# A change to a kernel

A Trainium2 kernel in Tile. Each change is traced through the code before it is run; then its result is given, and at the end why.

## The reference

~~~python
import jax, jax.numpy as jnp
from jax import lax
import numpy as np
D_MODEL = 1024
BATCH = 1
SEQ = 512
DEPTH = 1
POOL_WIDTH = D_MODEL // 2
POOL_GROUPS = 4
POOL_GROUP_WIDTH = POOL_WIDTH // POOL_GROUPS
POOL_WINDOWS = (2, 4, 8, 16)
CONV_WIDTH = D_MODEL // 2
CONV_KERNEL = 31
N_BRANCHES = 2
IN_WIDTH = POOL_WIDTH + 2 * CONV_WIDTH + N_BRANCHES * D_MODEL
PEER_HEADS = 8
PEER_KEY_DIM = 256
PEER_HALF_DIM = PEER_KEY_DIM // 2
N_KEYS = 128
N_EXPERTS = N_KEYS * N_KEYS
PEER_TOPK_HALF = 16
PEER_TOPK = 16
PEER_CHUNK = 128
N_MOD = 6
EPS = 1e-6
kernel_name = "hybrid_pool_conformer_peer_adaln"
def rmsnorm(x, g):
    xf = x.astype(jnp.float32)
    y = xf * lax.rsqrt(jnp.mean(xf * xf, axis=-1, keepdims=True) + EPS)
    return (y * g.astype(jnp.float32)).astype(x.dtype)
def layernorm(x, g, b):
    xf = x.astype(jnp.float32)
    mu = jnp.mean(xf, axis=-1, keepdims=True)
    var = jnp.mean(jnp.square(xf - mu), axis=-1, keepdims=True)
    y = (xf - mu) * lax.rsqrt(var + EPS)
    return (y * g.astype(jnp.float32) + b.astype(jnp.float32)).astype(x.dtype)
def causal_window_mean(xg, w):
    s = xg.shape[1]
    xf = xg.astype(jnp.float32)
    cs = jnp.cumsum(xf, axis=1)
    shifted = jnp.pad(cs, ((0, 0), (w, 0), (0, 0)))[:, :s]
    count = jnp.minimum(jnp.arange(1, s + 1), w).astype(jnp.float32)[None, :, None]
    return ((cs - shifted) / count).astype(xg.dtype)
def pool_branch(p, pool_w, pool_scale, pool_up):
    b, s, _ = p.shape
    pooled = jnp.concatenate(
        [causal_window_mean(p[..., i * POOL_GROUP_WIDTH:(i + 1) * POOL_GROUP_WIDTH], w)
         for i, w in enumerate(POOL_WINDOWS)], axis=-1)
    mixed = (pooled - p).reshape(b, s, POOL_GROUPS, POOL_GROUP_WIDTH)
    mixed = jnp.einsum('bsgc,gcd->bsgd', mixed, pool_w).reshape(b, s, POOL_WIDTH)
    return (mixed * pool_scale) @ pool_up
def conformer_branch(a, dw_kernel, dw_bias, ln_g, ln_b, conv_out):
    glu = a[..., :CONV_WIDTH] * jax.nn.sigmoid(a[..., CONV_WIDTH:])
    y = lax.conv_general_dilated(
        glu, dw_kernel[:, None, :].astype(glu.dtype), window_strides=(1,),
        padding=[(CONV_KERNEL - 1, 0)], dimension_numbers=('NWC', 'WIO', 'NWC'),
        feature_group_count=CONV_WIDTH) + dw_bias
    y = layernorm(y, ln_g, ln_b)
    y = y * jax.nn.sigmoid(y)
    return y @ conv_out
def peer(h, w_query, keys_1, keys_2, expert_u, expert_v):
    b, s, d = h.shape
    flat = h.reshape(b * s // PEER_CHUNK, PEER_CHUNK, d)
    def chunk_fn(hc):
        q = (hc @ w_query).reshape(PEER_CHUNK, PEER_HEADS, PEER_KEY_DIM)
        s1 = jnp.einsum('chk,nk->chn', q[..., :PEER_HALF_DIM], keys_1)
        s2 = jnp.einsum('chk,nk->chn', q[..., PEER_HALF_DIM:], keys_2)
        v1, i1 = lax.top_k(s1, PEER_TOPK_HALF)
        v2, i2 = lax.top_k(s2, PEER_TOPK_HALF)
        cand = (v1[..., :, None] + v2[..., None, :]).reshape(PEER_CHUNK, PEER_HEADS, -1)
        cand_idx = (i1[..., :, None] * N_KEYS + i2[..., None, :]).reshape(PEER_CHUNK, PEER_HEADS, -1)
        top_s, pos = lax.top_k(cand, PEER_TOPK)
        experts = jnp.take_along_axis(cand_idx, pos, axis=-1)
        gate = jax.nn.softmax(top_s.astype(jnp.float32), axis=-1).astype(hc.dtype)
        u = jnp.take(expert_u, experts, axis=0)
        act = jax.nn.gelu(jnp.einsum('chkd,cd->chk', u, hc))
        v = jnp.take(expert_v, experts, axis=0)
        return jnp.einsum('chk,chkd->cd', gate * act, v)
    return lax.map(chunk_fn, flat).reshape(b, s, d)
def setup_inputs(seed: int = 0) -> dict:
    key = jax.random.key(seed)
    ks = jax.random.split(key, 24)
    def nrm(k, shape, scale):
        return jax.random.normal(k, shape, jnp.float32) * scale
    def gain(k, shape):
        return 1.0 + 0.05 * jax.random.normal(k, shape, jnp.float32)
    L = DEPTH
    return {
        "x": nrm(ks[0], (BATCH, SEQ, D_MODEL), 1.0),
        "c": nrm(ks[1], (BATCH, D_MODEL), 1.0),
        "ada_w": nrm(ks[2], (L, D_MODEL, N_MOD * D_MODEL), 0.5 * D_MODEL ** -0.5),
        "ada_b": nrm(ks[3], (L, N_MOD * D_MODEL), 0.01),
        "norm1_g": gain(ks[4], (L, D_MODEL)),
        "w_in": nrm(ks[5], (L, D_MODEL, IN_WIDTH), D_MODEL ** -0.5),
        "b_in": nrm(ks[6], (L, IN_WIDTH), 0.01),
        "pool_w": nrm(ks[7], (L, POOL_GROUPS, POOL_GROUP_WIDTH, POOL_GROUP_WIDTH), POOL_GROUP_WIDTH ** -0.5),
        "pool_scale": gain(ks[8], (L, POOL_WIDTH)),
        "pool_up": nrm(ks[9], (L, POOL_WIDTH, D_MODEL), POOL_WIDTH ** -0.5),
        "dw_kernel": nrm(ks[10], (L, CONV_KERNEL, CONV_WIDTH), CONV_KERNEL ** -0.5),
        "dw_bias": nrm(ks[11], (L, CONV_WIDTH), 0.01),
        "conv_ln_g": gain(ks[12], (L, CONV_WIDTH)),
        "conv_ln_b": nrm(ks[13], (L, CONV_WIDTH), 0.01),
        "conv_out": nrm(ks[14], (L, CONV_WIDTH, D_MODEL), CONV_WIDTH ** -0.5),
        "w_out": nrm(ks[15], (L, D_MODEL, D_MODEL), D_MODEL ** -0.5),
        "norm2_g": gain(ks[16], (L, D_MODEL)),
        "w_query": nrm(ks[17], (L, D_MODEL, PEER_HEADS * PEER_KEY_DIM), D_MODEL ** -0.5),
        "sub_keys_1": nrm(ks[18], (L, N_KEYS, PEER_HALF_DIM), PEER_HALF_DIM ** -0.5),
        "sub_keys_2": nrm(ks[19], (L, N_KEYS, PEER_HALF_DIM), PEER_HALF_DIM ** -0.5),
        "expert_u": nrm(ks[20], (L, N_EXPERTS, D_MODEL), D_MODEL ** -0.5),
        "expert_v": nrm(ks[21], (L, N_EXPERTS, D_MODEL), PEER_HEADS ** -0.5),
        "final_g": gain(ks[22], (D_MODEL,)),
    }
def reference(x, c, ada_w, ada_b, norm1_g, w_in, b_in, pool_w, pool_scale, pool_up,
              dw_kernel, dw_bias, conv_ln_g, conv_ln_b, conv_out, w_out, norm2_g,
              w_query, sub_keys_1, sub_keys_2, expert_u, expert_v, final_g):
    c_act = jax.nn.silu(c)
    for l in range(DEPTH):
        mod = c_act @ ada_w[l] + ada_b[l]
        shift1, scale1, gate1, shift2, scale2, gate2 = [
            m[:, None, :] for m in jnp.split(mod, N_MOD, axis=-1)]
        h = rmsnorm(x, norm1_g[l]) * (1.0 + scale1) + shift1
        proj = h @ w_in[l] + b_in[l]
        p = proj[..., :POOL_WIDTH]
        a = proj[..., POOL_WIDTH:POOL_WIDTH + 2 * CONV_WIDTH]
        g = proj[..., POOL_WIDTH + 2 * CONV_WIDTH:]
        y_pool = pool_branch(p, pool_w[l], pool_scale[l], pool_up[l])
        y_conv = conformer_branch(a, dw_kernel[l], dw_bias[l], conv_ln_g[l], conv_ln_b[l], conv_out[l])
        merged = jax.nn.sigmoid(g[..., :D_MODEL]) * y_pool + jax.nn.sigmoid(g[..., D_MODEL:]) * y_conv
        x = x + gate1 * (merged @ w_out[l])
        h2 = rmsnorm(x, norm2_g[l]) * (1.0 + scale2) + shift2
        x = x + gate2 * peer(h2, w_query[l], sub_keys_1[l], sub_keys_2[l], expert_u[l], expert_v[l])
    return rmsnorm(x, final_g)
_drawn_inputs = setup_inputs
def setup_inputs(seed=0):
    import zlib
    import numpy as np
    out = dict(_drawn_inputs(seed))
    spreads = {}
    factors = {'ada_b': 5.793,
     'norm1_g': 4.995,
     'b_in': 32.221,
     'pool_scale': 6.507,
     'dw_bias': 53.14,
     'conv_ln_g': 48.409,
     'conv_ln_b': 64.0,
     'norm2_g': 22.096}
    for name, (base, spread) in spreads.items():
        noise = np.random.default_rng([zlib.crc32(name.encode()), seed]).standard_normal(out[name].shape)
        drawn = base * np.exp(spread * noise) if base else spread * noise
        out[name] = __import__('jax').numpy.asarray(drawn.astype(out[name].dtype))
    for name, factor in factors.items():
        out[name] = (out[name] * factor).astype(out[name].dtype)
    return out
~~~

## The kernel

This version passes the check below. Parts that the changes do not touch are left out, as marked.

~~~python
from contextlib import ExitStack
import concourse.bass as bass
import concourse.tile as tile
from concourse import mybir
from concourse.masks import make_identity
F32 = mybir.dt.float32
F16 = mybir.dt.float16
I32 = mybir.dt.int32
U32 = mybir.dt.uint32
AF = mybir.ActivationFunctionType
OP = mybir.AluOpType
AX = mybir.AxisListType
PSUM = bass.MemoryType.PSUM
P = 128
T = 512
D = 1024
NDC = D // P
NH = 8
TOPK = 16
HK = NH * TOPK
NB = 128
NA = T - NB
NTILE = 128
KCONV = 31
EPS = 1e-6
WS = 256.0
IWS = 1.0 / WS
VS = 64.0
GS = 4096.0
TG = 8
TST = 16
NS = 49
LAG, SPEND, DB, HOLD, VX = 3, 1.1, 3, 4, 1
LASTN = 3
TV = 4
SW = 0.9
WSP = 0.5
BU, BV = 2.75, 0.9
STAIR = [TOPK // (a + 1) for a in range(TOPK)]
NCAND = sum(STAIR)
STARTS = [sum(STAIR[:a]) for a in range(TOPK)]
COLS = {}
_n = 0
for _name, _w in (("c", 8), ("ada_b", 48), ("norm1_g", 8), ("norm2_g", 8), ("b_in", 28),
                  ("pool_scale", 4), ("dw_bias", 4), ("conv_ln_g", 4), ("conv_ln_b", 4),
                  ("dw_kernel", 4 * KCONV)):
    COLS[_name] = (_n, _w)
    _n += _w
NCOLS = _n
def body(tc, xt, cols, c_row, ada_t, win, pool_w, pup, cvo, wout, wq, keys, ut, un, vn, fg, out, dbg=None):
    nc = tc.nc
    V, A, G, PE, SP = nc.vector, nc.scalar, nc.gpsimd, nc.tensor, nc.sync
    es = ExitStack()
    const = es.enter_context(tc.tile_pool(name="const", bufs=1))
    stream = es.enter_context(tc.tile_pool(name="stream", bufs=1))
    dram = es.enter_context(tc.tile_pool(name="dram", bufs=1, space=bass.MemoryType.DRAM))
    ps_s = es.enter_context(tc.tile_pool(name="ps_s", bufs=2, space=PSUM))
    es.enter_context(tc.manual_schedule())
    def dump(name, ap):
        if dbg is not None and name in dbg:
            SP.dma_start(dbg[name], ap)
    def bc_row(ap, n):
        return bass.AP(tensor=ap.tensor, offset=ap.offset, ap=[[0, P], [1, n]])
    colt = const.tile([P, NCOLS], F32, name="colt")
    SP.dma_start(colt, cols)
    def col(name):
        o, w = COLS[name]
        return colt[:, o:o + w]
    ident = const.tile([P, P], F32, name="ident")
    make_identity(nc, ident)
    identh = const.tile([P, P], F16, name="identh")
    V.tensor_copy(identh, ident)
    ones_d = const.tile([P, P], F32, name="ones_d")
    V.memset(ones_d, 1.0 / D)
    ones_c = const.tile([P, P], F32, name="ones_c")
    V.memset(ones_c, 1.0 / 512)
    eps = const.tile([P, 1], F32, name="eps")
    V.memset(eps, EPS)
    keyt = const.tile([P, 2, P], F32, name="keyt")
    h2hi = const.tile([P, NDC, T], F16, name="h2hi")
    h2lo = const.tile([P, NDC, T], F16, name="h2lo")
    h2b = const.tile([P, D], F32, name="h2b")
    gate2 = const.tile([P, D], F32, name="gate2")
    x1d = dram.tile([T // P, P, D], F32, name="x1d")
    wd = dram.tile([NA // TST, P, P, TST], F32, name="wd")
    def load_unit(src, bufs=4, pool=None):
        f = (pool or stream).tile([P, 1024], F32, name="unit_f", tag="f32", bufs=bufs)
        SP.dma_start(f, src)
        return f
    def split_unit(f, scale, bufs=4, pool=None):
        pool = pool or stream
        hi = pool.tile([P, 1024], F16, name="unit_hi", tag="hi", bufs=bufs)
        lo = pool.tile([P, 1024], F16, name="unit_lo", tag="lo", bufs=bufs)
        A.activation(hi, f, AF.Copy, scale=scale)
        V.scalar_tensor_tensor(lo, f, scale, hi, op0=OP.mult, op1=OP.subtract)
        return hi, lo
# ... lines 97 to 99 left out
    loaded, halves, used = {}, {}, [0]
    def run_ahead(n, nl=4, ns=3):
        for j in range(n, min(n + nl, len(units))):
            if j not in loaded:
                loaded[j] = load_unit(units[j])
        for j in range(n, min(n + ns, len(units))):
            if j not in halves:
                halves[j] = split_unit(loaded[j], WS)
    def next_unit():
        n = used[0]
        used[0] += 1
        run_ahead(n)
        return halves.pop(n)
    fill = []
    def spend(us, width=1):
        k = 0
        while us > 0 and fill:
            g = fill[k % min(width, len(fill))]
            try:
                us -= next(g)
                k += 1
            except StopIteration:
                fill.remove(g)
        return us
    def mm3(o, a, b, start, stop):
        PE.matmul(o, a[0], b[0], start=start, stop=False)
        PE.matmul(o, a[0], b[1], start=False, stop=False)
        PE.matmul(o, a[1], b[0], start=False, stop=stop)
    xs_ = ExitStack()
    xp = xs_.enter_context(tc.tile_pool(name="xp", bufs=1, side="right"))
    x_t = xp.tile([P, NDC, T], F32, name="x_t")
    fs = ExitStack()
    front = fs.enter_context(tc.tile_pool(name="front", bufs=1))
    psf = fs.enter_context(tc.tile_pool(name="psf", bufs=1, space=PSUM))
    def ps():
        return psf.tile([P, 512], F32, name="mm", tag="mm", bufs=4)
    def dense(rhs, p=None):
        hi, lo = next_unit()
        p = ps()
        for k in range(NDC):
            s = slice(k * P, (k + 1) * P)
            mm3(p, (hi[:, s], lo[:, s]), (rhs[0][:, k], rhs[1][:, k]), k == 0, k == NDC - 1)
        return p
    crow = front.tile([P, D], F32, name="crow")
    SP.dma_start(crow, bc_row(c_row, D))
    for k in range(NDC):
        SP.dma_start(x_t[:, k], xt[:, k])
    A.activation(crow, crow, AF.Silu)
    mods = [const.tile([P, NDC], F32, name=f"mod{b}") for b in range(6)]
    sig = front.tile([P, 16, T], F32, name="sig")
    pn1 = psf.tile([P, 512], F32, name="ssq", tag="st", bufs=2)
    for k in range(NDC):
        sq = front.tile([P, 512], F32, name="sq", tag="sql", bufs=4)
        A.activation(sq, x_t[:, k], AF.Square)
        PE.matmul(pn1, ones_d, sq, start=(k == 0), stop=(k == NDC - 1))
    rstd = front.tile([P, 512], F32, name="rstd")
    A.activation(rstd, pn1, AF.Sqrt, bias=eps)
    shift1, a1 = mods[0], mods[1]
    for u in range(2 * NDC):
        f = load_unit(ada_t[u])
        b, j = divmod(u, NDC)
        V.scalar_tensor_tensor(f, f, 1.0, crow, op0=OP.mult, op1=OP.mult, accum_out=mods[b][:, j:j + 1])
        if u == 7:
            V.tensor_tensor(shift1, shift1, col("ada_b")[:, 0:8], op=OP.add)
            V.reciprocal(rstd, rstd)
        if u >= 8:
            V.tensor_tensor(sig[:, u - 8], x_t[:, u - 8], rstd, op=OP.mult)
    V.tensor_tensor(a1, a1, col("ada_b")[:, 8:16], op=OP.add)
    V.scalar_tensor_tensor(a1, a1, 1.0, col("norm1_g"), op0=OP.add, op1=OP.mult)
    run_ahead(0, ns=0)
    def modulate(acol, scol, hi, lo, n):
        for k in range(NDC + 1):
            if k < NDC:
                A.activation(hi[:, k], sig[:, k], AF.Identity, scale=acol[:, k:k + 1], bias=scol[:, k:k + 1])
                V.tensor_scalar(sig[:, k], sig[:, k], acol[:, k:k + 1], scol[:, k:k + 1], op0=OP.mult, op1=OP.add)
            if k:
                V.tensor_tensor(lo[:, k - 1], sig[:, k - 1], hi[:, k - 1], op=OP.subtract)
            if k in (1, 4):
                run_ahead(n, nl=1 + k // 4, ns=1 + k // 4)
    hhi = front.tile([P, NDC, T], F16, name="hhi")
    hlo = front.tile([P, NDC, T], F16, name="hlo")
    modulate(a1, shift1, hhi, hlo, 0)
    dump("hhi", hhi)
    bin_ = col("b_in")
    yc = front.tile([P, 4, T], F32, name="yc")
    dwk = front.tile([P, 4 * KCONV], F32, name="dwk")
    V.tensor_scalar(dwk, col("dw_kernel"), IWS, None, op0=OP.mult)
    bws = front.tile([P, 4], F32, name="bws")
    V.tensor_scalar(bws, bin_[:, 4:8], WS, None, op0=OP.mult)
    PADC = KCONV - 1
    pw = front.tile([P, 4, P], F32, name="pw")
    SP.dma_start(pw, pool_w)
    SP.dma_start(keyt, keys)
    rec = front.tile([P, 4, 16], F32, name="rec")
    for q in range(4):
        for i in range(16):
            G.memset(rec[:, q, i:i + 1], 1.0 / min(i + 1, 2 << q))
    mxhi = front.tile([P, 4, T], F16, name="mxhi")
    mxlo = front.tile([P, 4, T], F16, name="mxlo")
    ychi = front.tile([P, 4, T], F16, name="ychi")
    yclo = front.tile([P, 4, T], F16, name="yclo")
    def conv(q, g):
        y = yc[:, q]
        V.tensor_scalar(y, g[:, 0:T], dwk[:, q * KCONV:q * KCONV + 1], col("dw_bias")[:, q:q + 1],
                        op0=OP.mult, op1=OP.add)
        yield 0.6
        for i in range(1, KCONV):
            V.scalar_tensor_tensor(y, g[:, i:i + T], dwk[:, q * KCONV + i:q * KCONV + i + 1], y,
                                   op0=OP.mult, op1=OP.add)
            yield 0.68
    def windows(q, p):
        pt = front.tile([P, 16 + T], F32, name="pt", bufs=2)
        G.memset(pt[:, :16], 0.0)
        A.activation(pt[:, 16:], p, AF.Identity, scale=IWS, bias=bin_[:, q:q + 1])
        cur, step = pt, 1
        while step < (2 << q):
            nx = front.tile([P, 16 + T], F32, name="win%d" % step, tag="pwa" if step in (1, 4) else "pwb", bufs=1)
            if 4 * step <= (2 << q):
                G.memset(nx[:, :16], 0.0)
            G.tensor_tensor(nx[:, 16:], cur[:, 16:], cur[:, 16 - step:16 - step + T], op=OP.add)
            cur, step = nx, 2 * step
        return cur, pt
    def pooled(q, cur, pt):
        df = front.tile([P, T], F32, name="df", tag="df", bufs=2)
        V.scalar_tensor_tensor(df, cur[:, 16:], 0.5 / (1 << q), pt[:, 16:], op0=OP.mult, op1=OP.subtract)
        V.tensor_tensor(df[:, :16], cur[:, 16:32], rec[:, q], op=OP.mult)
        V.tensor_tensor(df[:, :16], df[:, :16], pt[:, 16:32], op=OP.subtract)
        return df
    def pool_map(q, df):
        pm = ps()
        PE.matmul(pm, pw[:, q], df, start=True, stop=True)
        A.activation(mxhi[:, q], pm, AF.Copy, scale=col("pool_scale")[:, q:q + 1])
        V.scalar_tensor_tensor(mxlo[:, q], pm, col("pool_scale")[:, q:q + 1], mxhi[:, q],
                               op0=OP.mult, op1=OP.subtract)
    nada = [2 * NDC]
    adaf = []
    def ada_load():
        if nada[0] < 6 * NDC:
            f = front.tile([P, D], F32, name="ada_f", tag="ada_f", bufs=3)
            SP.dma_start(f, ada_t[nada[0]])
            adaf.append((nada[0], f))
            nada[0] += 1
    def ada_step():
        if adaf:
            u, f = adaf.pop(0)
            b, j = divmod(u, NDC)
            G.tensor_tensor(f, f, crow, op=OP.mult)
            A.activation(f, f, AF.Copy, accum_out=mods[b][:, j:j + 1])
            if j == NDC - 1:
                G.tensor_tensor(mods[b], mods[b], col("ada_b")[:, b * 8:(b + 1) * 8], op=OP.add)
    lnorm = {}
    def ln_mean():
        pmu = psf.tile([P, 512], F32, name="mu", tag="st", bufs=2)
        for q in range(4):
            PE.matmul(pmu, ones_c, yc[:, q], start=(q == 0), stop=(q == 3))
        for q in range(4):
            V.tensor_tensor(yc[:, q], yc[:, q], pmu, op=OP.subtract)
        lnorm["sq"] = []
        for q in range(4):
            sq = front.tile([P, 512], F32, name="sql", tag="sql", bufs=4)
            A.activation(sq, yc[:, q], AF.Square)
            lnorm["sq"].append(sq)
    def ln_var():
        pv = psf.tile([P, 512], F32, name="var", tag="st", bufs=2)
        for q in range(4):
            PE.matmul(pv, ones_c, lnorm["sq"][q], start=(q == 0), stop=(q == 3))
        lnorm["r"] = front.tile([P, 512], F32, name="rstdc", tag="rstd")
        A.activation(lnorm["r"], pv, AF.Sqrt, bias=eps)
        V.reciprocal(lnorm["r"], lnorm["r"])
        for q in range(4):
            V.tensor_tensor(yc[:, q], yc[:, q], lnorm["r"], op=OP.mult)
        for q in range(4):
            A.activation(yc[:, q], yc[:, q], AF.Silu, scale=col("conv_ln_g")[:, q:q + 1],
                         bias=col("conv_ln_b")[:, q:q + 1])
            A.activation(ychi[:, q], yc[:, q], AF.Copy)
            V.tensor_tensor(yclo[:, q], yc[:, q], ychi[:, q], op=OP.subtract)
    at = {}
    def after(n, f, *a):
        at.setdefault(n, []).append((f, a))
    gated, wins, dfs = {}, {}, {}
    ada_load()
    def do_df(q):
        dfs[q] = pooled(q, *wins[q])
    def do_map(q):
        pool_map(q, dfs[q])
    for n, j in enumerate(order):
        budget = 3.9
        p = dense((hhi, hlo))
        if 8 <= j < 12:
            sg = gated[j - 8] = front.tile([P, T], F32, name="sg", bufs=2)
            A.activation(sg, p, AF.Sigmoid, scale=IWS, bias=bin_[:, j:j + 1])
        elif 4 <= j < 8:
            g = front.tile([P, PADC + T], F32, name="glu", bufs=4)
            G.memset(g[:, :PADC], 0.0)
            V.scalar_tensor_tensor(g[:, PADC:], p, bws[:, j - 4:j - 3], gated[j - 4], op0=OP.add, op1=OP.mult)
            fill.append(conv(j - 4, g))
            budget -= 0.7
        elif j < 4:
            wins[j] = windows(j, p)
            after(n + 2, do_df, j)
            after(n + 4, do_map, j)
        else:
            A.activation(sig[:, j - 12], p, AF.Sigmoid, scale=IWS, bias=bin_[:, j:j + 1])
        for f, a in at.get(n, []):
            f(*a)
# ... lines 305 to 307 left out
        spend(budget, 2)
        if not fill and n > 12 and "c" not in lnorm:
            lnorm["c"] = n
            after(n + 2, ln_mean)
            after(n + 4, ln_var)
# ... lines 313 to 318 left out
    def half(rhs):
        hi, lo = next_unit()
        r = []
        for jj in range(2):
            p = ps()
            for k in range(4):
                s = slice(k * 256 + jj * P, k * 256 + (jj + 1) * P)
                mm3(p, (hi[:, s], lo[:, s]), (rhs[0][:, k], rhs[1][:, k]), k == 0, k == 3)
            r.append(p)
        return r
    for u in range(4):
        for jj, p in enumerate(half((mxhi, mxlo))):
            j = 2 * u + jj
            V.scalar_tensor_tensor(sig[:, j], p, IWS, sig[:, j], op0=OP.mult, op1=OP.mult)
        for f, a in at.get(nu + u, []):
            f(*a)
        ada_step()
        ada_load()
    mghi, mglo = hhi, hlo
    for u in range(4):
        for jj, p in enumerate(half((ychi, yclo))):
            j = 2 * u + jj
            m = front.tile([P, T], F32, name="m", tag="sql", bufs=4)
            V.scalar_tensor_tensor(m, p, IWS, sig[:, 8 + j], op0=OP.mult, op1=OP.mult)
            G.tensor_tensor(m, m, sig[:, j], op=OP.add)
            A.activation(mghi[:, j], m, AF.Copy)
            V.tensor_tensor(mglo[:, j], m, mghi[:, j], op=OP.subtract)
        ada_step()
        ada_load()
    while adaf or nada[0] < 6 * NDC:
        ada_step()
        ada_load()
    gate1, shift2, a2 = mods[2], mods[3], mods[4]
    V.tensor_scalar(gate1, gate1, IWS, None, op0=OP.mult)
    V.scalar_tensor_tensor(a2, a2, 1.0, col("norm2_g"), op0=OP.add, op1=OP.mult)
    pn2 = psf.tile([P, 512], F32, name="ssq2", tag="st", bufs=2)
    sqs = {}
    for j in range(NDC + 1):
        if j < NDC:
            p = dense((mghi, mglo))
            V.scalar_tensor_tensor(x_t[:, j], p, gate1[:, j:j + 1], x_t[:, j], op0=OP.mult, op1=OP.add)
            sqs[j] = front.tile([P, 512], F32, name="sq2", tag="sql", bufs=4)
            A.activation(sqs[j], x_t[:, j], AF.Square)
        if j:
            PE.matmul(pn2, ones_d, sqs[j - 1], start=(j == 1), stop=(j == NDC))
    dump("x1t", x_t)
    rstd2 = front.tile([P, 512], F32, name="rstd2", tag="rstd")
    A.activation(rstd2, pn2, AF.Sqrt, bias=eps)
    V.reciprocal(rstd2, rstd2)
    for k in range(NDC):
        V.tensor_tensor(sig[:, k], x_t[:, k], rstd2, op=OP.mult)
    modulate(a2, shift2, h2hi, h2lo, used[0])
    fs.close()
    ring = es.enter_context(tc.tile_pool(name="ring", bufs=1, reuse_waits="tile"))
    bsel = es.enter_context(tc.tile_pool(name="bsel", bufs=1, reuse_waits="tile"))
    eidx = bsel.tile([P, HK], I32, name="eidx")
    bgate = bsel.tile([P, HK], F32, name="bgate")
    pre = bsel.tile([P, HK], F32, name="pre")
    rs = ExitStack()
    sel = rs.enter_context(tc.tile_pool(name="sel", bufs=1, reuse_waits="tile"))
    psr = rs.enter_context(tc.tile_pool(name="psr", bufs=1, space=PSUM))
    S = {}
    cur = {}
    def u_steps(n):
        while n > 0:
            if not cur:
                cur.update(i=len(S), k=0, w=next_unit(), p=ps_s.tile([P, NA], F32, name="s_ps", tag="s_ps", bufs=2))
            k = cur["k"]
            hi, lo = cur["w"]
            s = slice(k * P, (k + 1) * P)
            mm3(cur["p"], (hi[:, s], lo[:, s]), (h2hi[:, k, NB:], h2lo[:, k, NB:]), k == 0, k == NDC - 1)
            cur["k"] += 1
            n -= 1
            if cur["k"] == NDC:
                sg = ring.tile([P, NA], F32, name="s_sb", tag="s_sb", bufs=NS)
                A.activation(sg, cur["p"], AF.Gelu_apprx_tanh, scale=IWS)
                S[cur["i"]] = sg
                cur.clear()
    i16 = sel.tile([P, TOPK, NH], F16, name="i16")
    for j in range(TOPK):
        G.memset(i16[:, j], float(j))
    i128 = sel.tile([P, P, TG], F16, name="i128")
    G.iota(i128, pattern=[[1, P], [0, TG]], base=0, channel_multiplier=0,
           allow_small_or_imprecise_dtypes=True)
    vals = [[sel.tile([P, NH, TOPK], F32, name=f"v{t}{s}") for s in range(2)] for t in range(4)]
    idxs = [[sel.tile([P, NH, TOPK], U32, name=f"i{t}{s}") for s in range(2)] for t in range(4)]
    def natural(src, dst, hf):
        p = psr.tile([P, 4, P], F32, name="nat", tag="w", bufs=3)
        for k in range(4):
            src(p[:, k], hf * 4 + k)
        A.activation(dst, p.rearrange("p a b -> p (a b)"), AF.Copy)
    def x1_piece(t, hf):
        xs = xp.tile([P, 512], F32, name="xs", bufs=2)
        natural(lambda o, k: PE.transpose(o, x_t[:, k, t * P:(t + 1) * P], ident), xs, hf)
        SP.dma_start(x1d[t, :, hf * 512:(hf + 1) * 512], xs)
    def h2_piece(hf):
        def src(o, k):
            PE.matmul(o, h2hi[:, k, 0:P], identh, start=True, stop=False)
            PE.matmul(o, h2lo[:, k, 0:P], identh, start=False, stop=True)
        natural(src, h2b[:, hf * 512:(hf + 1) * 512], hf)
    def gate_piece(hf):
        def src(o, k):
            gb = xp.tile([P, P], F32, name="gb", bufs=2)
            A.activation(gb, mods[5][:, k:k + 1].to_broadcast([P, P]), AF.Copy)
            PE.matmul(o, gb, ident, start=True, stop=True)
        natural(src, gate2[:, hf * 512:(hf + 1) * 512], hf)
    pieces = [(x1_piece, (t, hf)) for t in range(4) for hf in range(2)]
    pieces += [(f, (hf,)) for f in (h2_piece, gate_piece) for hf in range(2)]
    def top16(ch, sc):
        hd, hf = divmod(ch, 2)
        vi = [(vals[t][hf], idxs[t][hf], wqp.tile([P, P], F32, name="s2", bufs=4)) for t in range(4)]
        for t, (v, ix, s2) in enumerate(vi):
            V.max(v[:, hd, 0:8], sc[:, t])
        for t, (v, ix, s2) in enumerate(vi):
            V.max_index(ix[:, hd, 0:8], v[:, hd, 0:8], sc[:, t])
        for t, (v, ix, s2) in enumerate(vi):
            V.match_replace(s2, v[:, hd, 0:8], sc[:, t], -3.0e38)
        for t, (v, ix, s2) in enumerate(vi):
            V.max(v[:, hd, 8:16], s2)
        for t, (v, ix, s2) in enumerate(vi):
            V.max_index(ix[:, hd, 8:16], v[:, hd, 8:16], s2)
    top = sel.tile([P, 4, NH, TOPK], F32, name="top")
    pos = sel.tile([P, 4, NH, TOPK], U32, name="pos")
    def select(h0, t):
        v1, v2 = [v[:, h0:h0 + 4] for v in vals[t]]
        cand = sel.tile([P, 4, NCAND], F32, name="cand", bufs=2)
        def add(a0, na, nb, o0):
            o = cand[:, :, o0:o0 + na * nb].rearrange("p h (a b) -> p h a b", b=nb)
            V.tensor_tensor(o, v1[:, :, a0:a0 + na].unsqueeze(3).to_broadcast([P, 4, na, nb]),
                            v2[:, :, None, 0:nb].to_broadcast([P, 4, na, nb]), op=OP.add)
        for a in range(5):
            add(a, 1, STAIR[a], STARTS[a])
        add(5, 3, 2, STARTS[5])
        add(8, 8, 1, STARTS[8])
        yield 0.8
        hs = range(4)
        s2 = [sel.tile([P, NCAND], F32, name="c2", bufs=8) for h in hs]
# ... lines 456 to 469 left out
        yield 0.5
    wqs = ExitStack()
    wqp = wqs.enter_context(tc.tile_pool(name="wqp", bufs=1, reuse_waits="tile"))
    qs = {}
    for ch in range(17):
        if ch < 16:
            hi, lo = next_unit()
            p = psr.tile([P, 512], F32, name="q_ps", tag="q", bufs=2)
            for k in range(NDC):
                s = slice(k * P, (k + 1) * P)
                mm3(p, (hi[:, s], lo[:, s]), (h2hi[:, k], h2lo[:, k]), k == 0, k == NDC - 1)
            qs[ch] = wqp.tile([P, 512], F32, name="qs", bufs=2)
            A.activation(qs[ch], p, AF.Copy, scale=IWS)
        if ch:
            p2 = psr.tile([P, 4, P], F32, name="sc_ps", tag="sc", bufs=1)
            for t in range(4):
                PE.matmul(p2[:, t], qs[ch - 1][:, t * P:(t + 1) * P], keyt[:, (ch - 1) % 2], start=True, stop=True)
            sc = wqp.tile([P, 4, P], F32, name="sc", bufs=3)
            A.activation(sc, p2, AF.Copy)
            top16(ch - 1, sc)
        if ch == 8:
            for t in range(4):
                fill.append(select(0, t))
        spend(SW)
        if pieces:
            f, a = pieces.pop(0)
            f(*a)
    assert not pieces
    dump("h2b", h2b)
    wqs.close()
    xs_.close()
    aT = sel.tile([P, 2, NA], F16, name="aT")
    gT = sel.tile([P, 2, NA], F16, name="gT")
    gL = sel.tile([P, NA], F32, name="gL")
    ss_ = ExitStack()
    sel2 = ss_.enter_context(tc.tile_pool(name="sel2", bufs=1, side="right", reuse_waits="tile"))
    def tree_sum(x, n):
        while n > 1:
            h = n // 2
            V.tensor_tensor(x[:, 0:h], x[:, 0:h], x[:, n - h:n], op=OP.add)
            n = n - h
            yield 0.07 + n * HK / 1024 * 0.55
    late = []
    slot = 0
    ex = sel2.tile([P, 4, NH, TOPK], F32, name="ex")
    sm = sel2.tile([P, 4, NH], F32, name="sm")
    gt = sel2.tile([P, 4, HK], F32, name="gt")
    def softmax():
        tv = top.rearrange("p t h k -> p (t h) k")
        V.tensor_tensor(ex.rearrange("p t h k -> p (t h) k"), tv, tv[:, :, 0:1].to_broadcast([P, 4 * NH, TOPK]),
                        op=OP.subtract)
        late.append((exps, (), slot))
        yield 0.6
    def exps():
        A.activation(ex, ex, AF.Exp)
        fill.insert(0, gates())
    def gates():
        sv = sm.rearrange("p t h -> p (t h)")
        V.tensor_reduce(sv, ex.rearrange("p t h k -> p (t h) k"), axis=AX.X, op=OP.add)
        V.reciprocal(sv, sv)
        yield 0.9
        for t in range(4):
            o = bgate if t == 0 else gt[:, t]
            V.tensor_tensor(o.rearrange("p (k h) -> p k h", h=NH), ex[:, t].rearrange("p h k -> p k h"),
                            sm[:, t, None, :].to_broadcast([P, TOPK, NH]), op=OP.mult)
            done.add(t)
            yield 0.2
    done = set()
    def decode(t, sel2):
        pf = sel2.tile([P, HK], F16, name="pf", bufs=2 if t else 1)
        V.tensor_copy(pf.rearrange("p (k h) -> p k h", h=NH), pos[:, t].rearrange("p h k -> p k h"))
        ge = sel2.tile([P, 15, HK], F16, name="ge", tag="ge", bufs=DB if t else 1)
# ... lines 542 to 547 left out
        gi = sel2.tile([P, HK], I32, name="gi", bufs=2 if t else 1)
        ra = sel2.tile([P, 2, HK], F16, name="ra", bufs=2 if t else 1)
        V.tensor_copy(gi, ge[:, 0])
        yield 0.15
        V.tensor_single_scalar(gi, gi, 6, op=OP.arith_shift_right)
# ... lines 553 to 559 left out
        it = sel2.tile([P, 2, HK], F16, name="it", bufs=3 if t else 1)
        for s in range(2):
            ixh = sel2.tile([P, TOPK, NH], F16, name="ixh", bufs=2 if t else 1)
            V.tensor_copy(ixh, idxs[t][s].rearrange("p h a -> p a h"))
            eq = sel2.tile([P, TOPK, HK], F16, name="eq", tag="ge", bufs=DB if t else 1)
# ... lines 565 to 575 left out
        if t == 0:
            ef = sel2.tile([P, HK], F32, name="ef", bufs=1)
# ... lines 578 to 583 left out
    def turn(t, it):
        c0 = (t - 1) * P
        assert t in done
        for s in range(2):
            pt_ = psr.tile([P, P], F16, name="tp", tag="q", bufs=2)
            PE.transpose(pt_, it[:, s], identh)
            A.activation(aT[:, s, c0:c0 + P], pt_, AF.Copy)
        pt_ = psr.tile([P, P], F32, name="tpg", tag="sc", bufs=1)
        PE.transpose(pt_, gt[:, t], ident)
        A.activation(gT[:, 0, c0:c0 + P], pt_, AF.Copy, scale=GS)
        V.scalar_tensor_tensor(gL[:, c0:c0 + P], pt_, GS, gT[:, 0, c0:c0 + P], op0=OP.mult, op1=OP.subtract)
        A.activation(gT[:, 1, c0:c0 + P], gL[:, c0:c0 + P], AF.Copy)
    def one_hots(g):
        t0 = g * TG
        o1, o2, oh = [wpool.tile([P, P, TG], F16, name=n, bufs=2) for n in ("o1", "o2", "oh")]
        ol = wpool.tile([P, P, TV], F16, name="ol", bufs=2)
        la = wpool.tile([P, TG - TV, P], F16, name="la", bufs=2)
        def bc(ap, n=TG):
            return ap[:, None, t0:t0 + n].to_broadcast([P, P, n])
        V.tensor_tensor(o2, bc(aT[:, 1]), i128, op=OP.is_equal)
        V.tensor_tensor(o1, bc(aT[:, 0]), i128, op=OP.is_equal)
        V.tensor_tensor(oh, o2, bc(gT[:, 0]), op=OP.mult)
        V.tensor_tensor(ol, o2[:, :, 0:TV], bc(gT[:, 1], TV), op=OP.mult)
        return o1, o2, oh, ol, la
    def lows(g, o):
        t0 = g * TG
        for t in range(TV, TG):
            A.activation(o[4][:, t - TV], o[1][:, :, t], AF.Copy, scale=gL[:, t0 + t:t0 + t + 1])
    wst = [None]
    def w_build(g, o):
        o1, o2, oh, ol, la = o
        t0 = g * TG
        if t0 % TST == 0:
            wst[0] = wpool.tile([P, P, TST], F32, name="wst", bufs=2)
        for q in range(TG // 4):
            p = psr.tile([P, 4, P], F32, name="w_ps", tag="w", bufs=3)
# ... lines 620 to 627 left out
    def selection():
        for t in range(4):
            yield from select(4, t)
        yield from softmax()
        fill.append(decodes(1, 3))
        fill.append(decodes(2))
    def decodes(*ts):
        for t in ts:
            yield from decode(t, sel2)
    fill.append(selection())
    slot = 0
    while fill or late:
# ... lines 640 to 644 left out
        if slot > 1:
            spend(SPEND, 2)
    ss_.close()
    fill.append(decode(0, sel))
    ws_ = ExitStack()
    wpool = ws_.enter_context(tc.tile_pool(name="wpool", bufs=1, side="right", reuse_waits="tile"))
    NG = NA // TG
# ... lines 652 to 655 left out
    for g in range(NG):
        nxt = one_hots(g + 1) if g + 1 < NG else None
        n = left[0] // (NG - g)
        left[0] -= n
        u_steps(n)
        w_build(g, hots)
        if nxt:
            lows(g + 1, nxt)
        owed = spend(owed + WSP)
        hots = nxt
    assert not fill
    u_steps((NS - len(S)) * NDC - cur.get("k", 0))
    ws_.close()
    rs.close()
    main = es.enter_context(tc.tile_pool(name="main", bufs=1, reuse_waits="tile"))
    psv = es.enter_context(tc.tile_pool(name="psv", bufs=1, space=PSUM))
    bw = main.tile([P, HK], F32, name="bw")
    bacc = main.tile([P, D], F32, name="bacc")
    acc = [[psv.tile([P, 512], F32, name=f"acc{t}{h}") for h in range(2)] for t in range(NA // P)]
    W8 = 8
    NBUF = 4
    def gather(n):
        t = main.tile([P, D], F32, name="gat", tag="gat", bufs=NBUF)
        k = n % HK
        G.indirect_dma_start(out=t, out_offset=None, in_=un if n < HK else vn,
                             in_offset=bass.IndirectOffsetOnAxis(ap=eidx[:, k:k + 1], axis=0))
        return t
    gat = {}
    def b_step(n):
        for m in range(n, min(n + NBUF, 2 * HK)):
            if m not in gat:
                gat[m] = gather(m)
        t = gat.pop(n)
        gat[n] = None
        if n < HK:
            V.scalar_tensor_tensor(t, t, 1.0, h2b, op0=OP.mult, op1=OP.mult, accum_out=pre[:, n:n + 1])
            return
        k = n - HK
        if k == 0:
# ... lines 695 to 699 left out
    vl, vs, gs, wr = {}, {}, {}, {}
    def v_ahead(i, nl, ns):
        own = len(S) < NTILE or i == 0
        if not own:
            nl, ns = nl + VX, ns + VX
        for j in range(i, min(i + nl, NTILE)):
            if j not in vl:
                vl[j] = load_unit(vn[j * P:(j + 1) * P, :], bufs=2, pool=main) if own else \
                    load_unit(vn[j * P:(j + 1) * P, :])
        for j in range(i, min(i + ns, NTILE)):
            if j not in vs:
                vs[j] = split_unit(vl[j], VS, bufs=3, pool=main) if own else split_unit(vl[j], VS)
    def w_load(b):
        if b < NTILE // W8 and b not in wr:
            wr[b] = main.tile([P, NA // TST, W8, TST], F32, name="wr", bufs=2)
            SP.dma_start(wr[b].rearrange("p c i t -> p c (i t)"),
                         wd[:, :, b * W8:(b + 1) * W8, :].rearrange("c p i t -> p c (i t)"))
    def g_tile(i):
        if i >= NTILE:
            return
        g = main.tile([P, NA], F32, name="g", bufs=2)
        V.tensor_tensor(g.rearrange("p (c t) -> p c t", t=TST), S[i].rearrange("p (c t) -> p c t", t=TST),
                        wr[i // W8][:, :, i % W8, :], op=OP.mult)
        ghi = main.tile([P, NA], F16, name="ghi", bufs=3)
        glo = main.tile([P, NA], F16, name="glo", bufs=3)
        A.activation(ghi, g, AF.Copy)
        V.tensor_tensor(glo, g, ghi, op=OP.subtract)
        gs[i] = ghi, glo
    def rows_out(t):
        x = xr[t]
        y = main.tile([P, D], F32, name="y", tag="gat", bufs=NBUF)
        sq = main.tile([P, D], F32, name="ysq", tag="gat", bufs=NBUF)
        r = main.tile([P, 2], F32, name="rsd", bufs=2)
# ... lines 733 to 756 left out
    def v_mul(i, t, st, sp):
        vhi, vlo = vs[i]
        ghi, glo = gs[i]
        ts_ = slice(t * P, (t + 1) * P)
        for h in range(2):
            PE.matmul(acc[t][h], ghi[:, ts_], vhi[:, h * 512:(h + 1) * 512], start=st, stop=False)
            PE.matmul(acc[t][h], ghi[:, ts_], vlo[:, h * 512:(h + 1) * 512], start=False, stop=False)
        for h in range(2):
            PE.matmul(acc[t][h], glo[:, ts_], vhi[:, h * 512:(h + 1) * 512], start=False, stop=sp)
# ... lines 766 to 786 left out
    xr = {t: main.tile([P, D], F32, name="xr", tag="f32", bufs=2) for t in (0, 1)}
# ... lines 788 to 801 left out
    def colv(v):
        return v.reshape(-1, P).T
    def lhs_units(w):
        n = w.shape[1] // P
        return w.reshape(NDC, P, n, P).transpose(2, 1, 0, 3).reshape(n, P, D)
    def half_units(w):
        return w.reshape(4, P, 4, 256).transpose(2, 1, 0, 3).reshape(4, P, D)
# ... lines 809 to 829 left out
def kernel(**inputs):
    import concourse.bacc as bacc
    from concourse.bass_utils import run_bass_kernel_spmd
    arrays = layouts(inputs)
    nc = bacc.Bacc("TRN2", target_bir_lowering=False, num_devices=1)
    aps = {k: nc.dram_tensor(k, v.shape, mybir.dt.from_np(v.dtype), kind="ExternalInput").ap()
           for k, v in arrays.items()}
    out = nc.dram_tensor("out", (T, D), F32, kind="ExternalOutput").ap()
    with tile.TileContext(nc, schedule_with_timeline_sim=True) as tc:
        body(tc, out=out, **aps)
    r = run_bass_kernel_spmd(nc, [arrays], core_ids=[0])
    return r.results[0]["out"].reshape(1, T, D)
~~~

## The check

Each version is built for the chip and then run in the instruction-level simulator with its race detector on. The run must end, and the outputs must be finite and agree with the reference within bounds. A version can fail by a data race, a semaphore race, a deadlock, NaN or inf, wrong values, a read of memory that it has not written, or a refusal by the build. The simulator fills memory that was never written with NaN and refuses most reads of bytes that still belong to an earlier tile. Tile gives a tile its slot at its first write; tiles of one tag take their slots in the order in which the code first writes them, while other ready work may be reordered; a deadlock over slots is found when the kernel is built.

## Change 1, to the kernel above

~~~diff
--- before.py
+++ after.py
@@ -34,7 +34,11 @@
 LASTN = 3
 TV = 4
 SW = 0.9
-WSP = 0.5
+WSP = 0.3
+ADAB = 3
+FU = 3
+NPC = 6
+POOLK = (1, 3, 5, 7)
 BU, BV = 2.75, 0.9
 STAIR = [TOPK // (a + 1) for a in range(TOPK)]
 NCAND = sum(STAIR)
@@ -130,7 +134,8 @@
     x_t = xp.tile([P, NDC, T], F32, name="x_t")
     fs = ExitStack()
     front = fs.enter_context(tc.tile_pool(name="front", bufs=1))
-    psf = fs.enter_context(tc.tile_pool(name="psf", bufs=1, space=PSUM))
+    pfs = ExitStack()
+    psf = pfs.enter_context(tc.tile_pool(name="psf", bufs=1, space=PSUM))
     def ps():
         return psf.tile([P, 512], F32, name="mm", tag="mm", bufs=4)
     def dense(rhs, p=None):
@@ -154,34 +159,69 @@
         PE.matmul(pn1, ones_d, sq, start=(k == 0), stop=(k == NDC - 1))
     rstd = front.tile([P, 512], F32, name="rstd")
     A.activation(rstd, pn1, AF.Sqrt, bias=eps)
-    shift1, a1 = mods[0], mods[1]
-    for u in range(2 * NDC):
-        f = load_unit(ada_t[u])
-        b, j = divmod(u, NDC)
-        V.scalar_tensor_tensor(f, f, 1.0, crow, op0=OP.mult, op1=OP.mult, accum_out=mods[b][:, j:j + 1])
-        if u == 7:
-            V.tensor_tensor(shift1, shift1, col("ada_b")[:, 0:8], op=OP.add)
-            V.reciprocal(rstd, rstd)
-        if u >= 8:
-            V.tensor_tensor(sig[:, u - 8], x_t[:, u - 8], rstd, op=OP.mult)
-    V.tensor_tensor(a1, a1, col("ada_b")[:, 8:16], op=OP.add)
-    V.scalar_tensor_tensor(a1, a1, 1.0, col("norm1_g"), op0=OP.add, op1=OP.mult)
-    run_ahead(0, ns=0)
-    def modulate(acol, scol, hi, lo, n):
-        for k in range(NDC + 1):
+    def load_ada(u):
+        f = front.tile([P, D], F32, name="ada_f", tag="ada_f", bufs=ADAB)
+        SP.dma_start(f, ada_t[u])
+        return f
+    def modulate(k, acol, scol, r, hi, lo):
+        V.scalar_tensor_tensor(sig[:, k], x_t[:, k], acol[:, k:k + 1], r, op0=OP.mult, op1=OP.mult)
+        A.activation(hi[:, k], sig[:, k], AF.Identity, bias=scol[:, k:k + 1])
+        V.scalar_tensor_tensor(lo[:, k], sig[:, k], scol[:, k:k + 1], hi[:, k], op0=OP.add, op1=OP.subtract)
+    def first_units(n, psum, rhs, per_chunk):
+        for j in range(n):
+            run_ahead(0 if not used[0] else used[0], nl=j + 1, ns=0)
+        outs = [psum() for _ in range(n)]
+        n0 = used[0]
+        used[0] += n
+        for k in range(NDC + n):
             if k < NDC:
-                A.activation(hi[:, k], sig[:, k], AF.Identity, scale=acol[:, k:k + 1], bias=scol[:, k:k + 1])
-                V.tensor_scalar(sig[:, k], sig[:, k], acol[:, k:k + 1], scol[:, k:k + 1], op0=OP.mult, op1=OP.add)
-            if k:
-                V.tensor_tensor(lo[:, k - 1], sig[:, k - 1], hi[:, k - 1], op=OP.subtract)
-            if k in (1, 4):
-                run_ahead(n, nl=1 + k // 4, ns=1 + k // 4)
+                per_chunk(k)
+            for j in range(n):
+                c = k - 1 - j
+                if 0 <= c < NDC:
+                    hi, lo = halves[n0 + j]
+                    s = slice(c * P, (c + 1) * P)
+                    mm3(outs[j], (hi[:, s], lo[:, s]), (rhs[0][:, c], rhs[1][:, c]), c == 0, c == NDC - 1)
+        for j in range(n):
+            halves.pop(n0 + j)
+        return outs
+    yc = front.tile([P, 4, T], F32, name="yc")
     hhi = front.tile([P, NDC, T], F16, name="hhi")
     hlo = front.tile([P, NDC, T], F16, name="hlo")
-    modulate(a1, shift1, hhi, hlo, 0)
+    shift1, a1 = mods[0], mods[1]
+    early = {}
+    def start_load(j):
+        if j < NDC:
+            for b in range(2):
+                n = (2 * j + b) % 5
+                if n < 3:
+                    early[b, j] = load_ada(b * NDC + j)
+                else:
+                    f = early[b, j] = yc[:, 2 * n - 6:2 * n - 4].rearrange("p a b -> p (a b)")
+                    SP.dma_start(f, ada_t[b * NDC + j])
+    start_load(0)
+    start_load(1)
+    def start_chunk(k):
+        run_ahead(0, nl=min(k + 1, FU + 1), ns=min(k, FU))
+        start_load(k + 2)
+        for b in range(2):
+            f = early.pop((b, k))
+            m = mods[b][:, k:k + 1]
+            if b == 1 and k in POOLK:
+                G.tensor_tensor(f, f, crow, op=OP.mult)
+                A.activation(f, f, AF.Copy, accum_out=m)
+            else:
+                V.scalar_tensor_tensor(f, f, 1.0, crow, op0=OP.mult, op1=OP.mult, accum_out=m)
+        s = slice(k, k + 1)
+        V.tensor_tensor(shift1[:, s], shift1[:, s], col("ada_b")[:, s], op=OP.add)
+        V.tensor_tensor(a1[:, s], a1[:, s], col("ada_b")[:, 8 + k:9 + k], op=OP.add)
+        if k == 0:
+            V.reciprocal(rstd, rstd)
+        V.scalar_tensor_tensor(a1[:, s], a1[:, s], 1.0, col("norm1_g")[:, s], op0=OP.add, op1=OP.mult)
+        modulate(k, a1, shift1, rstd, hhi, hlo)
+    firsts = first_units(FU, ps, (hhi, hlo), start_chunk)
     dump("hhi", hhi)
     bin_ = col("b_in")
-    yc = front.tile([P, 4, T], F32, name="yc")
     dwk = front.tile([P, 4 * KCONV], F32, name="dwk")
     V.tensor_scalar(dwk, col("dw_kernel"), IWS, None, op0=OP.mult)
     bws = front.tile([P, 4], F32, name="bws")
@@ -235,9 +275,7 @@
     adaf = []
     def ada_load():
         if nada[0] < 6 * NDC:
-            f = front.tile([P, D], F32, name="ada_f", tag="ada_f", bufs=3)
-            SP.dma_start(f, ada_t[nada[0]])
-            adaf.append((nada[0], f))
+            adaf.append((nada[0], load_ada(nada[0])))
             nada[0] += 1
     def ada_step():
         if adaf:
@@ -250,8 +288,11 @@
     lnorm = {}
     def ln_mean():
         pmu = psf.tile([P, 512], F32, name="mu", tag="st", bufs=2)
-        for q in range(4):
-            PE.matmul(pmu, ones_c, yc[:, q], start=(q == 0), stop=(q == 3))
+        ys = front.tile([P, 512], F32, name="ys", tag="sql", bufs=4)
+        G.tensor_tensor(ys, yc[:, 0], yc[:, 1], op=OP.add)
+        G.tensor_tensor(ys, ys, yc[:, 2], op=OP.add)
+        PE.matmul(pmu, ones_c, ys, start=True, stop=False)
+        PE.matmul(pmu, ones_c, yc[:, 3], start=False, stop=True)
         for q in range(4):
             V.tensor_tensor(yc[:, q], yc[:, q], pmu, op=OP.subtract)
         lnorm["sq"] = []
@@ -259,10 +300,12 @@
             sq = front.tile([P, 512], F32, name="sql", tag="sql", bufs=4)
             A.activation(sq, yc[:, q], AF.Square)
             lnorm["sq"].append(sq)
+            if q in (1, 2):
+                G.tensor_tensor(lnorm["sq"][0], lnorm["sq"][0], sq, op=OP.add)
     def ln_var():
         pv = psf.tile([P, 512], F32, name="var", tag="st", bufs=2)
-        for q in range(4):
-            PE.matmul(pv, ones_c, lnorm["sq"][q], start=(q == 0), stop=(q == 3))
+        PE.matmul(pv, ones_c, lnorm["sq"][0], start=True, stop=False)
+        PE.matmul(pv, ones_c, lnorm["sq"][3], start=False, stop=True)
         lnorm["r"] = front.tile([P, 512], F32, name="rstdc", tag="rstd")
         A.activation(lnorm["r"], pv, AF.Sqrt, bias=eps)
         V.reciprocal(lnorm["r"], lnorm["r"])
@@ -284,7 +327,7 @@
         pool_map(q, dfs[q])
     for n, j in enumerate(order):
         budget = 3.9
-        p = dense((hhi, hlo))
+        p = firsts[n] if n < FU else dense((hhi, hlo))
         if 8 <= j < 12:
             sg = gated[j - 8] = front.tile([P, T], F32, name="sg", bufs=2)
             A.activation(sg, p, AF.Sigmoid, scale=IWS, bias=bin_[:, j:j + 1])
@@ -353,21 +396,41 @@
     V.scalar_tensor_tensor(a2, a2, 1.0, col("norm2_g"), op0=OP.add, op1=OP.mult)
     pn2 = psf.tile([P, 512], F32, name="ssq2", tag="st", bufs=2)
     sqs = {}
-    for j in range(NDC + 1):
-        if j < NDC:
-            p = dense((mghi, mglo))
-            V.scalar_tensor_tensor(x_t[:, j], p, gate1[:, j:j + 1], x_t[:, j], op0=OP.mult, op1=OP.add)
-            sqs[j] = front.tile([P, 512], F32, name="sq2", tag="sql", bufs=4)
-            A.activation(sqs[j], x_t[:, j], AF.Square)
-        if j:
-            PE.matmul(pn2, ones_d, sqs[j - 1], start=(j == 1), stop=(j == NDC))
+    for j in range(NDC):
+        p = dense((mghi, mglo))
+        V.scalar_tensor_tensor(x_t[:, j], p, gate1[:, j:j + 1], x_t[:, j], op0=OP.mult, op1=OP.add)
+        sqs[j] = front.tile([P, 512], F32, name="sq2", tag="sql", bufs=4) if j else yc[:, 0]
+        A.activation(sqs[j], x_t[:, j], AF.Square)
+        if 0 < j < NDC - 1:
+            G.tensor_tensor(sqs[0], sqs[0], sqs[j], op=OP.add)
+    PE.matmul(pn2, ones_d, sqs[0], start=True, stop=False)
+    PE.matmul(pn2, ones_d, sqs[NDC - 1], start=False, stop=True)
     dump("x1t", x_t)
     rstd2 = front.tile([P, 512], F32, name="rstd2", tag="rstd")
     A.activation(rstd2, pn2, AF.Sqrt, bias=eps)
     V.reciprocal(rstd2, rstd2)
-    for k in range(NDC):
-        V.tensor_tensor(sig[:, k], x_t[:, k], rstd2, op=OP.mult)
-    modulate(a2, shift2, h2hi, h2lo, used[0])
+    pfs.close()
+    prs = ExitStack()
+    psr = prs.enter_context(tc.tile_pool(name="psr", bufs=1, space=PSUM))
+    def natural(src, dst, hf):
+        p = psr.tile([P, 4, P], F32, name="nat", tag="w", bufs=3)
+        for k in range(4):
+            src(p[:, k], hf * 4 + k)
+        A.activation(dst, p.rearrange("p a b -> p (a b)"), AF.Copy)
+    def x1_piece(t, hf):
+        xs = xp.tile([P, 512], F32, name="xs", bufs=2)
+        natural(lambda o, k: PE.transpose(o, x_t[:, k, t * P:(t + 1) * P], ident), xs, hf)
+        SP.dma_start(x1d[t, :, hf * 512:(hf + 1) * 512], xs)
+    pieces = [(x1_piece, (t, hf)) for t in range(4) for hf in range(2)]
+    for _ in range(NPC):
+        f, a = pieces.pop(0)
+        f(*a)
+    def second_chunk(k):
+        run_ahead(used[0] - 2, nl=4, ns=min(2 + k, 4))
+        modulate(k, a2, shift2, rstd2, h2hi, h2lo)
+    def q_tile():
+        return psr.tile([P, 512], F32, name="q_ps", tag="q", bufs=2)
+    firsts = first_units(2, q_tile, (h2hi, h2lo), second_chunk)
     fs.close()
     ring = es.enter_context(tc.tile_pool(name="ring", bufs=1, reuse_waits="tile"))
     bsel = es.enter_context(tc.tile_pool(name="bsel", bufs=1, reuse_waits="tile"))
@@ -376,7 +439,6 @@
     pre = bsel.tile([P, HK], F32, name="pre")
     rs = ExitStack()
     sel = rs.enter_context(tc.tile_pool(name="sel", bufs=1, reuse_waits="tile"))
-    psr = rs.enter_context(tc.tile_pool(name="psr", bufs=1, space=PSUM))
     S = {}
     cur = {}
     def u_steps(n):
@@ -402,15 +464,6 @@
            allow_small_or_imprecise_dtypes=True)
     vals = [[sel.tile([P, NH, TOPK], F32, name=f"v{t}{s}") for s in range(2)] for t in range(4)]
     idxs = [[sel.tile([P, NH, TOPK], U32, name=f"i{t}{s}") for s in range(2)] for t in range(4)]
-    def natural(src, dst, hf):
-        p = psr.tile([P, 4, P], F32, name="nat", tag="w", bufs=3)
-        for k in range(4):
-            src(p[:, k], hf * 4 + k)
-        A.activation(dst, p.rearrange("p a b -> p (a b)"), AF.Copy)
-    def x1_piece(t, hf):
-        xs = xp.tile([P, 512], F32, name="xs", bufs=2)
-        natural(lambda o, k: PE.transpose(o, x_t[:, k, t * P:(t + 1) * P], ident), xs, hf)
-        SP.dma_start(x1d[t, :, hf * 512:(hf + 1) * 512], xs)
     def h2_piece(hf):
         def src(o, k):
             PE.matmul(o, h2hi[:, k, 0:P], identh, start=True, stop=False)
@@ -422,7 +475,6 @@
             A.activation(gb, mods[5][:, k:k + 1].to_broadcast([P, P]), AF.Copy)
             PE.matmul(o, gb, ident, start=True, stop=True)
         natural(src, gate2[:, hf * 512:(hf + 1) * 512], hf)
-    pieces = [(x1_piece, (t, hf)) for t in range(4) for hf in range(2)]
     pieces += [(f, (hf,)) for f in (h2_piece, gate_piece) for hf in range(2)]
     def top16(ch, sc):
         hd, hf = divmod(ch, 2)
@@ -473,11 +525,14 @@
     qs = {}
     for ch in range(17):
         if ch < 16:
-            hi, lo = next_unit()
-            p = psr.tile([P, 512], F32, name="q_ps", tag="q", bufs=2)
-            for k in range(NDC):
-                s = slice(k * P, (k + 1) * P)
-                mm3(p, (hi[:, s], lo[:, s]), (h2hi[:, k], h2lo[:, k]), k == 0, k == NDC - 1)
+            if ch < 2:
+                p = firsts[ch]
+            else:
+                hi, lo = next_unit()
+                p = q_tile()
+                for k in range(NDC):
+                    s = slice(k * P, (k + 1) * P)
+                    mm3(p, (hi[:, s], lo[:, s]), (h2hi[:, k], h2lo[:, k]), k == 0, k == NDC - 1)
             qs[ch] = wqp.tile([P, 512], F32, name="qs", bufs=2)
             A.activation(qs[ch], p, AF.Copy, scale=IWS)
         if ch:
@@ -667,6 +722,7 @@
     u_steps((NS - len(S)) * NDC - cur.get("k", 0))
     ws_.close()
     rs.close()
+    prs.close()
     main = es.enter_context(tc.tile_pool(name="main", bufs=1, reuse_waits="tile"))
     psv = es.enter_context(tc.tile_pool(name="psv", bufs=1, space=PSUM))
     bw = main.tile([P, HK], F32, name="bw")
~~~

### Trace

1. Hunks in order.
- Constants: `WSP` 0.3, new `ADAB=3`, `FU=3`, `NPC=6`, `POOLK`.
- `psf` moves to its own stack `pfs`.
- Start-up: `load_ada` (tag `ada_f`, 3 slots), per-chunk `modulate`, `first_units`, `start_load` (into `ada_f` or into halves of `yc`), `start_chunk`; three `mm` PSUM tiles open together.
- `ada_load` calls `load_ada`.
- `ln_mean`, `ln_var`: GpSimd pre-sums, new `ys` in tag `sql` (4 slots).
- Main loop takes `firsts[n]` for n<3.
- Second norm: `sqs[0]` is `yc[:, 0]`, GpSimd sums; `pfs.close()`, `psr` opens early, six `x1_piece`, `first_units(2, ...)` in tag `q`.
- `psr`, `natural`, `x1_piece`, `pieces` leave their old places; query loop uses `firsts[ch]`; `prs.close()`.

2. Which buffer does each early load take? `n = (2 * j + b) % 5`, with A for `ada_f`, Y0 for `yc[:, 0:2]` (n=3), Y1 for `yc[:, 2:4]` (n=4); each half is 1024 fp32 and contiguous.
- j=0: A, A. j=1: A, Y0. j=2: Y1, A. j=3: A, A. j=4: Y0, Y1. j=5: A, A. j=6: A, Y0. j=7: Y1, A.

3. When is each load issued against the read of the buffer's previous content? `start_load(0)` and `start_load(1)` come first; `start_chunk(k)` calls `start_load(k + 2)` before `early.pop((b, k))` and the multiply.
- Load with index i=2j+b reuses the buffer of index i-5. At chunk k the new indices are 2k+4 and 2k+5; their predecessors are 2k-1 (unit (1,k-1), already read in chunk k-1) and 2k (unit (0,k), read later in this same chunk).
- So the load of (1,k+2) is written in program order before the read of (0,k) in the same buffer class.

4. Case `ada_f`. Chunk 0: (0,2) goes to Y1, first use. (1,2), index 5, is a fourth `ada_f` tile; three are live: (0,0), (1,0), (0,1). It needs the release of (0,0), whose reader is the VectorE `scalar_tensor_tensor(f, f, 1.0, crow, ...)` of chunk 0. These are distinct tiles, so the DMA waits for the slot on the SP queue. Does that reader need anything behind the DMA on SP? It needs `crow`, its own load and earlier VectorE work, none of which waits for a later load. No cycle forms on SP. At chunk 1, (0,3) needs (1,0) released, done; (1,3) needs (0,1), read in chunk 1 by VectorE after `split_unit` of unit 0, loaded earlier. The wait resolves.

5. Case `yc`, where there is no slot rotation: the halves are views of one tile, and dependencies follow program order of the accesses.
- Index 2k+5 lands on Y0 or Y1 when 2k mod 5 is 3 or 4: k=2 (index 4, Y1) and k=4 (index 8, Y0).
- Chunk 2: `start_load(4)` has b=0: n=8%5=3, Y0; previous content (1,1) was read in chunk 1. b=1: n=9%5=4, `yc[:, 2:4]`, loaded with `ada_t[8 + 4]`. The previous content is `early[0, 2]`, loaded at chunk 0 with `ada_t[2]` into the same `yc[:, 2:4]`.
- Has `early[0, 2]` been read? Its pop is in chunk 2, after `start_load(k + 2)`. It has not. The DMA of `ada_t[12]` overwrites `ada_t[2]`, ordered as write after write, and the read is ordered after it.
- `mods[0][:, 2]` becomes the dot product of `ada_t[12]` with `crow`, that is scale1 chunk 4 in place of shift1 chunk 2.
- The instruction is in place: `scalar_tensor_tensor(f, f, 1.0, crow, ...)` leaves `ada_t[12]*crow` in Y1. At chunk 4 `early[1, 4]` is the same Y1 (k=4 is not in `POOLK`, so VectorE): `mods[1][:, 4]` becomes the sum of `ada_t[12]*crow*crow`.
- Chunk 4: `start_load(6)`: (0,6) n=12%5=2, `ada_f`; (1,6) n=13%5=3, Y0, loaded with `ada_t[14]`. Y0 holds `early[0, 4]` (`ada_t[4]`), popped only afterwards. `mods[0][:, 4]` takes scale1 chunk 6's rows, and `mods[1][:, 6]` at chunk 6 is multiplied by `crow` twice.
- Chunk 5: (0,7) n=4, Y1, after the chunk 4 read of (1,4); correct. (1,7) n=0, `ada_f`.
- Four columns are wrong: shift1 chunks 2 and 4, scale1 chunks 4 and 6. Entries of mod have spread about 0.5 times the rms of silu(c), roughly 0.3; `a1` is then multiplied by `norm1_g` near 5. Three of eight chunks of h carry errors, those of chunks 4 and 6 likely of tens of percent. All values are finite, written and ordered.

6. Could something stop the build or run first? `first_units` with n=3: the opening loop calls `run_ahead(0, nl=1..3, ns=0)`, loading units 0..2 (tag `f32`, 4 slots). Matmul of unit j starts at k=1+j with c=0 and reads `halves[j]`; `start_chunk(k)` splits up to `min(k, FU)` units: k=1 gives unit 0, k=2 unit 1, k=3 unit 2. Each exists in time. c=7 for j=2 needs k=10, and `range(NDC + n)` ends at 10. `nl` reaches 4 at k=3, unit 3, the fourth slot. Three `mm` banks of four, each with own `start`.

7. Second `first_units`, n=2: `used[0]` is raised by 2, so `run_ahead(used[0] - 2, ns=min(2 + k, 4))` splits n0..n0+3, four `hi`/`lo` slots. The last `dense` already split n0, n0+1. Slots of the two previous units free after their matmuls. The halves of n0, n0+1 are popped only at the end, and later `next_unit` starts at n0+2, so nothing is split twice. Tag `q` has 2 slots; ch=2 waits for the ScalarE copy of ch=0, which precedes it.

8. PSUM banks: `ps_s` 2, `psf` 4+2, then `psr` w 3 + q 2 + sc 1 after `pfs.close()`: 8 in each phase. `prs.close()` precedes `psv` (6 banks). `psr` outlives `fs.close()`, a pool in the other memory.

9. Tag `sql`: `ys` and four `sq` make five tiles in four slots; `ys` is last read by the matmul into `pmu`, which precedes every `sq`. Sums: `ys` = yc0+yc1+yc2, plus yc3; `sq[0]` gains sq1, sq2, then `sq[3]`. Second norm: `sqs[0]` gains 1..6, then `sqs[7]`. `yc[:, 0]` is free after `ychi`/`yclo`. GpSimd operands are all SBUF.

10. `modulate` computes x·a·r, then hi with bias and lo = (sig + shift) − hi, matching the old form; `V.reciprocal(rstd, rstd)` at k=0 precedes the first use. `pieces`: 2 left plus 4, emptied within 17 trips. Lines 97-99, 305-307, 313-318 and the `w_build` loop set-up are left out; `assert not fill` under `WSP = 0.3` depends on yields of `decode` that are partly left out. SBUF growth is small, as `ada_f` keeps 3 slots.

11. Weighing: the overwrite of `yc` halves in step 5 is certain on every schedule and yields finite wrong modulation. A build failure through `assert not fill` or a slot deadlock under `manual_schedule` is possible but not shown by the printed lines. The forecast is wrong values.

Verdict before the run: it gives wrong values (chance of passing: 3 in 100).

### Result

The version gave wrong values.

~~~text
output 0 (1, 512, 1024): relative error 4.160e-01 (under 2e-2 is asked for); farthest at (0, 486, 148): -7.714356422424316 for -0.9014317393302917
~~~

## Trying a fix

Step 5 found it: `start_load(k + 2)` refills a half of `yc` before `early.pop((b, k))` is read, which gives the relative error 4.160e-01 against 2e-2 in output 0. The refill has to be written after both reads of chunk `k`.

~~~diff
--- before.py
+++ after.py
@@ -204,5 +204,4 @@
     def start_chunk(k):
         run_ahead(0, nl=min(k + 1, FU + 1), ns=min(k, FU))
-        start_load(k + 2)
         for b in range(2):
             f = early.pop((b, k))
@@ -213,4 +212,5 @@
             else:
                 V.scalar_tensor_tensor(f, f, 1.0, crow, op0=OP.mult, op1=OP.mult, accum_out=m)
+        start_load(k + 2)
         s = slice(k, k + 1)
         V.tensor_tensor(shift1[:, s], shift1[:, s], col("ada_b")[:, s], op=OP.add)
~~~

Load index i reuses the buffer of index i-5. At chunk k the latest predecessor is 2k, now read before the refill, so every product sees its own rows. The new waits rest on VectorE, GpSimd and ScalarE work whose loads already stand ahead on SP, so no cycle forms. Sizes and slot counts are unchanged, and the failing version already built and ran. A second value fault hidden behind the large error is the remaining risk. Chance of passing: 93 in 100.

The patched version passed the check.

The run bears out the cause: with `start_load(k + 2)` behind both reads, the values agree with the reference; the patched version was not run on a chip. The patch cures the fault. The order of the loads on SP stays, because no other DMA stands between the old place and the new one. The try asks for more than the fault needs where it says that the refill has to follow both reads of chunk `k`: of the two, only the read of `(0, k)`, index 2k, has to come first, since the buffer of `(1, k)` is refilled one chunk later, by index 2k+6.

## Why change 1 failed

Tile takes its dependencies from the accesses in code order. A view of an existing tile gets no new slot, so a read written after a refill is ordered after it and takes the new content. With `n = (2 * j + b) % 5`, six units are held at the refill over five buffers. Before the change each unit went into a fresh tagged tile, whose slot waited for its last reader. A chip executes the same ordered program and would compute the same wrong columns (not run).

The trace in hindsight. Step 5 decided it: both overwrites and the four wrong columns over three chunks recount correctly, while the size of the error given there was an estimate. The result settles the doubts of steps 10 and 11: `assert not fill` held with `WSP = 0.3`, and the build found no slot deadlock, since the run ended and produced output. Step 10 rested on left-out lines for that assertion and said so. The trace named no second fault, and the patched version passed with the code of steps 6 to 10 unchanged.

To carry over. When prefetches rotate by hand through views of one tile rather than through tagged pool tiles, check for each trip that the load refilling a view stands in the code after the last read of its previous content; compare the ring length with the prefetch distance.
